# A change to a kernel

A Trainium2 kernel in raw Bass. Each change is traced through the code before it is run; then its result is given, and at the end why.

## The inputs

From the reference program:

~~~python
D_MODEL = 1024
BATCH = 1
SEQ = 128
DEPTH = 2
DEC_BATCH = 1
DEC_SEQ = 256
PAST_LEN = 128
GRID_W = 64
MIX_W = D_MODEL
NA_HEADS = 8
NA_HD = MIX_W // 2 // NA_HEADS
NA_W = NA_HEADS * NA_HD
NA_KH = 8
NA_KW = 16
NA_QCB = 16
NA_KCB = 32
CTX_QBLK = 128
GDN_HEADS = 4
GDN_DK = MIX_W // 2 // GDN_HEADS
GDN_DV = GDN_DK
GDN_W = GDN_HEADS * GDN_DV
CONV_K = 5
GDN_CHUNK = 64
ROPE_BASE = 10000.0
N_GROUPS = 4
EXP_PER_GROUP = 4
N_EXPERTS = N_GROUPS * EXP_PER_GROUP
TOP_K = 2
EXPERT_FF = D_MODEL // 2
EPS = 1e-6
N_IN = 3 * NA_W + 4 * GDN_W + 4 * GDN_HEADS
SPLITS = (NA_W, 2 * NA_W, 3 * NA_W, 3 * NA_W + 3 * GDN_W, 3 * NA_W + 4 * GDN_W, 3 * NA_W + 4 * GDN_W + 2 * GDN_HEADS)
kernel_name = "hybrid_na_gdn_hmoe_diffusion_step"
F32 = jnp.float32
~~~

The reference program's inputs, by name, type and shape:

~~~text
x_prompt: float32 [1, 128, 1024]
x_sample: float32 [1, 256, 1024]
c: float32 [1, 1024]
cache_k: float32 [1, 2, 128, 8, 64]
cache_v: float32 [1, 2, 128, 8, 64]
state_ssm: float32 [1, 2, 2, 4, 128, 128]
c_ctx: float32 [1024]
ada_w: float32 [2, 1024, 6144]
ada_b: float32 [2, 6144]
norm1_g: float32 [2, 1024]
norm2_g: float32 [2, 1024]
w_in: float32 [2, 1024, 3600]
w_out: float32 [2, 1024, 1024]
na_qn_g: float32 [2, 64]
na_kn_g: float32 [2, 64]
na_rpb: float32 [2, 8, 15, 31]
gdn_conv_w: float32 [2, 5, 1536]
gdn_a_log: float32 [2, 2, 4]
gdn_dt_bias: float32 [2, 2, 4]
gdn_norm_g: float32 [2, 128]
moe_w_rg: float32 [2, 1024, 4]
moe_b_rg: float32 [2, 4]
moe_w_re: float32 [2, 1024, 16]
moe_b_re: float32 [2, 16]
moe_w1: float32 [2, 16, 1024, 512]
moe_w3: float32 [2, 16, 1024, 512]
moe_w2: float32 [2, 16, 512, 1024]
~~~

## The kernel

This version passes the check below. Parts that the changes do not touch are left out, as marked.

~~~python
from contextlib import ExitStack
import concourse.bass as bass
import numpy as np
from concourse import mybir
ALU = mybir.AluOpType
ACT = mybir.ActivationFunctionType
F32 = mybir.dt.float32
BF16 = mybir.dt.bfloat16
I32 = mybir.dt.int32
U32 = mybir.dt.uint32
AX = mybir.AxisListType.X
P = 128
D = 1024
KC = D // P
CTX, LAT, PAST = 128, 256, 128
TOK = CTX + LAT
TILES = TOK // P
STREAM = [0, 1, 1]
DEPTH = 2
HEADS, HD = 8, 64
GRID_W, ROWS, NA_KW = 64, LAT // 64, 16
RPB_H, RPB_W = 15, 31
GH, GD = 4, 128
CONV = 5
N_IN = 3600
BA = 4 * GH
EXPERTS, GROUPS, PER = 16, 4, 4
# ... lines 28 to 30 left out
N_ADA, N_WIN, N_OUT = 12, 7, 2
EARLY = 4
# ... lines 33 to 36 left out
MOE_SLOTS = [0, 1, 2, 5, 3, 4]
STRIP, UNITS, QUAD = 32, 3, 4
CAPACITY = STRIP * UNITS
BATCHES = EXPERTS * UNITS // QUAD
UNITS_NA = TILES * HEADS
POINTS = UNITS_NA + 2
RULE_AT = 4
# ... lines 44 to 52 stand in the diff
        "ident": np.eye(P),
        "one": np.ones((P, 1)),
# ... lines 55 to 59 left out
    half = GD // 2
# ... lines 61 to 79 left out
    at, where, cols = 0, {}, []
# ... lines 81 to 86 left out
def pre_slabs():
    out = []
    for l in range(DEPTH):
        ada = [("ada", l, i) for i in range(EARLY, N_ADA)]
# ... lines 91 to 97 left out
    last = POINTS - 3
# ... lines 99 to 109 left out
    last = {r: max(s for s in range(UNITS) if r in quad_experts(s)) for r in range(QUAD)}
# ... lines 111 to 141 left out
    def __call__(self, sem, more=1):
# ... lines 143 to 146 left out
def heads(ap, n):
    return ap.unsqueeze(1).broadcast_to([ap.shape[0], n, ap.shape[1]])
def chunk(step, d):
    return (0, 1 + d, 2 - d)[step]
def flat(a):
    return a.rearrange("p h n -> p (h n)")
def program(nc, x_prompt, x_sample, c, cache_k, cache_v, state_ssm, c_ctx, ada_w, ada_b, norm1_g,
# ... lines 154 to 158 left out
    with ctx:
        def sb(name, shape, dt=F32):
            return ctx.enter_context(nc.sbuf_tensor(name, shape, dt))
        def sem(name):
            return ctx.enter_context(nc.semaphore(name))
        bank = [ctx.enter_context(nc.psum_tensor(f"bank{i}", [P, 512], F32)) for i in range(8)]
        tok_dram = nc.dram_tensor("tok_dram", [TOK, D], F32, kind="Internal").ap()
        raw_dram = nc.dram_tensor("raw_dram", [2, BLOCKS * MATS, BLOCK * BLOCK], F32, kind="Internal").ap()
        inv_dram = nc.dram_tensor("inv_dram", [2, 2, BLOCKS * MATS, BLOCK * BLOCK], F32, kind="Internal").ap()
        expert_dram = nc.dram_tensor("expert_dram", [(1 + OVER) * EXPERTS * CAP, D], F32, kind="Internal").ap()
        const = sb("const", list(tables.shape))
        ring = sb("ring", [P, PRE_SLOTS, SLAB])
# ... lines 171 to 177 left out
        w_ba = sb("w_ba", [P, DEPTH, KC, BA])
        w_rt = sb("w_rt", [P, DEPTH, KC, GROUPS + EXPERTS])
        b_rt = sb("b_rt", [P, DEPTH, GROUPS + EXPERTS])
        head_g = sb("head_g", [P, DEPTH, 2, HD])
        gdn_g = sb("gdn_g", [P, DEPTH, GD])
        gate_c = sb("gate_c", [P, DEPTH, 2, 8])
# ... lines 184 to 190 left out
        def tab(name):
            at, shape = where[name]
            size = int(np.prod(shape))
            flat = const[:, at:at + size]
            if len(shape) == 1:
                return flat
            names = "abcd"[:len(shape)]
            return flat.rearrange(f"p ({' '.join(names)}) -> p {' '.join(names)}",
                                  **{k: int(v) for k, v in zip(names, shape)})
        at_now = [0]
        def take(n, reset=None):
            if reset is not None:
                at_now[0] = reset
            at_now[0] += n
            assert at_now[0] <= ARENA, at_now[0]
            return arena[:, at_now[0] - n:at_now[0]]
# ... lines 207 to 214 left out
        v_sb = take(3 * 512).rearrange("p (t n) -> p t n", t=TILES)
        v_past = take(512)
        qT = take(4 * TOK).rearrange("p (h n) -> p h n", h=4)
        kT = take(4 * 512).rearrange("p (h n) -> p h n", h=4)
# ... lines 219 to 225 stand in the diff
        junk_c = take(768, 15360).rearrange("p (b t n) -> p b t n", b=2, t=TILES)
        CW = 2 + CTX + 2 + 2 + LAT + 2
        CO = CW - 4
        conv_in = take(2 * CW, 16384).rearrange("p (b n) -> p b n", b=2)
# ... lines 230 to 236 stand in the diff
        inv = work[:, 0:3072].rearrange("p (d m n) -> p d m n", d=2, m=MATS)
        inv_t = [work[:, a:a + 768].rearrange("p (m n) -> p m n", m=MATS) for a in (3072, 7168)]
# ... lines 239 to 246 left out
        k_end, state, v_new = by_head(sub_v), by_head(sub_x), by_head(sub_t)
# ... lines 248 to 288 left out
        choice = sm(96).rearrange("p (t c n) -> p t c n", t=TILES, c=2)
# ... lines 290 to 295 stand in the diff
        ada_full, ada_taken = sem("ada_full"), sem("ada_taken")
        slab_in = [sem(f"slab_in{i}") for i in range(PRE_SLOTS)]
        moe_in = [sem(f"moe_in{i}") for i in range(6)]
        c_exp, silu_c_ready = sem("c_exp"), sem("silu_c_ready")
        ss_ready, scale_ready = sem("ss_ready"), sem("scale_ready")
        x_half, x_ready = sem("x_half"), sem("x_ready")
        zn_ready = sem("zn_ready")
        past_in, kv_stored = sem("past_in"), sem("kv_stored")
        bias_in, bias_ready = [sem(f"bias_in{i}") for i in range(2)], sem("bias_ready")
        s_ready = sem("s_ready")
        pv_done, o_na_ready = sem("pv_done"), sem("o_na_ready")
        pads_ready, conv_ready, silu_ready = sem("pads_ready"), sem("conv_ready"), sem("silu_ready")
        gates_x, gates_e, gates_ready = sem("gates_x"), sem("gates_e"), sem("gates_ready")
        sq_ready, qr_ready, gq_normed = sem("sq_ready"), sem("qr_ready"), sem("gq_normed")
        zg_scaled = sem("zg_scaled")
# ... lines 311 to 316 stand in the diff
        og_ready = sem("og_ready")
        tok_stored = sem("tok_stored")
        logits_full, router_x, router_e = sem("logits_full"), sem("router_x"), sem("router_e")
        routed, counted = sem("routed"), sem("counted")
        y_in = [sem(f"y_in{t}") for t in range(TILES)]
        combine_a, combine_b, combine_c = map(sem, ("combine_a", "combine_b", "combine_c"))
        out_stored = sem("out_stored")
        def expert_sems(tag):
# ... lines 325 to 330 left out
            s = {k: sem(f"{tag}_{k}") for k in names}
            s["gathered"] = [sem(f"{tag}_gathered{b}") for b in range(2)]
            s["y_stored"] = [sem(f"{tag}_y_stored{b}") for b in range(2)]
            return s
        es = expert_sems("moe")
        spare = [expert_sems(f"over{l}") for l in range(DEPTH)]
        spare_in = [[sem(f"over{l}_in{i}") for i in range(6)] for l in range(DEPTH)]
# ... lines 338 to 357 left out
        def arrived(eng, *name):
            eng.wait_ge(slab_in[pre_slot[name]], 16 * pre_turn[name])
        PHASES, LOADS, PLACE, TURN, HELD = expert_plan()
        slab_job = {}
        job = {}
        block = ctx.enter_context(nc.Block())
        @block.tensor
        def _(pe):
# ... lines 366 to 381 left out
            def mm(out, lhsT, rhs, start=True, stop=True):
                return nc.tensor.matmul(out, lhsT, rhs, start=start, stop=stop)
# ... lines 384 to 419 left out
            for l in range(DEPTH):
# ... lines 421 to 427 left out
                def gate_rows(which):
                    for s in range(2):
                        for half in range(2):
                            c0 = (2, 5)[which - 1] * KC + 4 * half
# ... lines 432 to 435 left out
                def transposed_norm(which, t0=0, t1=TILES):
                    for t in range(t0, t1):
                        pe.wait_ge(scale_ready, n(scale_ready))
                        for half in range(2):
# ... lines 440 to 443 left out
                            for q in range(4):
                                c0 = (4 * half + q) * P
                                last = mm(b[:, q * P:(q + 1) * P], x[:, t, c0:c0 + P], (diag1, diag2)[which - 1][:, t, :])
                            last.then_inc(for_act if half else for_dve, 1)
                def tile_in(which, t):
                    pe.wait_ge(dve_emptied, job["norm", l, which, t, 0])
                    pe.wait_ge(act_emptied, job["norm", l, which, t, 1])
                transposed_norm(1)
                def token_major(i, t):
# ... lines 453 to 457 left out
                    slab_job["win", l, i] = ("act", jobs["act"])
                def qk_cols(i, t):
                    pe.wait_ge(zn_ready, 6 * l + 3 * i + t + 1)
                    b = act_bank("qkT", l, i, t)
                    tr4(b, (z, z_k)[i][:, t, :]).then_inc(for_act, 1)
                arrived(pe, "win", l, 6)
# ... lines 464 to 470 stand in the diff
                        last = mm(b[:, t * BA:(t + 1) * BA], hT[:, k, t * P:(t + 1) * P], w_ba[:, l, k, :],
                                  k == 0, k == KC - 1)
                last.then_inc(for_dve, 1)
                def conv_cols(f):
                    pe.wait_ge(silu_ready, n(silu_ready))
                    b = act_bank("conv_back", l, f)
                    off = (0, CTX + 4, CTX + 4 + P)
                    for t in range(TILES):
                        last = tr(b[:, t * P:(t + 1) * P], conv_acc[:, f % 2, off[t]:off[t] + P])
                    last.then_inc(for_act, 1)
# ... lines 481 to 488 left out
                def decay_sums(j):
                    pe.wait_ge(decay_rhs, n(decay_rhs))
                    b = act_bank("dt", l, j)
                    mm(b[:], tab(("gt", "lt")[j % 2]), flat(decay_m[:, j % 2])).then_inc(for_act, 1)
                for f in range(12):
# ... lines 494 to 500 left out
                    for k in range(KC):
                        last = mm(b[:, 0:TOK], w[:, k, (f % 4) * P:(f % 4 + 1) * P], hT[:, k, :], k == 0, k == KC - 1)
# ... lines 503 to 505 left out
                        decay_sums(f - 5)
# ... lines 507 to 513 stand in the diff
                        b = act_bank("gT", l, t, s)
                        for h in range(GH):
                            last = tr(b[:, h * P:(h + 1) * P], gq[:, t, s, h, :])
                        last.then_inc(for_act, 1)
                def head_products(t):
                    pe.wait_ge(act_emptied, job["gT", l, t, 0])
                    for pair in range(2):
                        b = dve_bank("kkq", l, t, pair)
                        for i in range(2):
                            h = 2 * pair + i
                            last = mm(b[:, 256 * i:256 * i + 256], gT[:, t, h, 0, :], flat(gT[:, t, h]))
# ... lines 525 to 530 stand in the diff
                head_cols(1)
                token_major(0, 2)
                head_products(1)
                head_cols(2)
                arrived(pe, "win", l, 1)
# ... lines 536 to 551 left out
                tr4(b, k_past).then_inc(for_act, 1)
                units = [(t, h) for t in range(TILES) for h in range(HEADS)]
                def score(u):
                    t, h = units[u]
                    half = slice(64 * (h % 2), 64 * (h % 2) + 64)
                    keys = slice(0, P) if t == 0 else slice(P, 512)
                    b = act_bank("score", l, u)
# ... lines 559 to 566 stand in the diff
                    pe.wait_ge(act_emptied, job["score", l, u])
                    b = act_bank("probs", l, u)
# ... lines 569 to 571 left out
                def weigh(u):
                    t, h = units[u]
                    pe.wait_ge(act_emptied, job["probs", l, u])
# ... lines 575 to 581 left out
                def mixed_cols(ready, count, src, *name):
                    pe.wait_ge(ready, count)
                    tr4(act_bank(*name), src).then_inc(for_act, 1)
                def blocks(i):
# ... lines 586 to 592 stand in the diff
                        for g in (0, 2):
                            i, j = blocks(g), blocks(g + 1)
                            mm(b[j, c], inv[i, 0, m, j], inv_t[0][i, m, 0:BLOCK])
                            last = mm(b[i, c], inv[j, 1, m, i], inv_t[1][j, m, BLOCK:64])
# ... lines 597 to 728 left out
                pe.wait_ge(dve_emptied, job["mod_col", "ada", l, 11])
                gate_rows(1)
                gate_rows(2)
                for j in range(N_OUT):
                    arrived(pe, "wout", l, j)
                    w = wide(pre_slot["wout", l, j])
                    for t in range(TILES):
                        if j == 0:
                            pe.wait_ge(act_emptied, job["og", l, t])
                        b = dve_bank("wout", l, j, t)
                        for k in range(KC):
                            last = mm(b[:], hT[:, k, t * P:(t + 1) * P], w[:, k, :], k == 0, k == KC - 1)
                        last.then_inc(for_dve, 1)
                    slab_job["wout", l, j] = ("dve", jobs["dve"])
                transposed_norm(2, 0, 2)
# ... lines 744 to 749 stand in the diff
                    last.then_inc(logits_full, 1)
# ... lines 751 to 783 left out
                def up(b, j, s_, w):
                    for k in range(KC):
                        for u, (r, _) in enumerate(strips(s_)):
                            at = slice(STRIP * u, STRIP * (u + 1))
                            last = mm(b[at, :], xT_e[:, j, k, at], wide(w[r])[:, k, :], k == 0, k == KC - 1)
                    return last
                def down(half, j, s_, w):
                    for k in range(4):
                        for u, (r, _) in enumerate(strips(s_)):
                            at = slice(STRIP * u, STRIP * (u + 1))
# ... lines 794 to 837 left out
                def run_spare(s, slab_sems, again):
                    with pe.Fori(0, EXPERTS // QUAD) as q:
                        for s_ in range(UNITS):
                            n = q * UNITS + (again * BATCHES + s_)
                            r0 = quad_experts(s_)[0]
# ... lines 843 to 857 left out
                pe.wait_ge(act_emptied, jobs["act"])
# ... lines 859 to 867 left out
        def _(sp):
# ... lines 869 to 872 left out
            sp.dma_start(rows[0:120, 1, :], gdn_conv_w.rearrange("l t (f p) -> (l t f) p", p=P)).then_inc(rows_in, 16)
# ... lines 874 to 879 stand in the diff
                dst = slot(MOE_SLOTS[position]).rearrange("p (o k n) -> p o k n", o=1, k=src.shape[2])
                sp.dma_start(dst, src).then_inc(done, 16)
            def slab_done(name):
                who, no = slab_job[name]
                sp.wait_ge({"dve": for_dve, "act": for_act, "ada": ada_full}[who], no)
            def store_y(s, n, j, row):
                sp.wait_ge(s["y"], n * 2 + 2)
# ... lines 887 to 902 stand in the diff
                    sp.wait_ge(solved, l + 1)
                    for d in range(2):
# ... lines 905 to 922 stand in the diff
                    s = pre_slot[name]
                    if held_before(PRE[l], i):
                        slab_done(held_before(PRE[l], i))
                    elif l:
# ... lines 927 to 941 stand in the diff
                    s = MOE_SLOTS[PLACE[slab]]
# ... lines 943 to 976 left out
            for t in range(TILES):
                sp.wait_ge(x_ready, TILES * (2 * DEPTH - 1) + t + 1)
                dst = y_prompt[0] if t == 0 else y_sample[0, (t - 1) * P:t * P]
                sp.dma_start(dst, x[:, t, :]).then_inc(out_stored, 16)
            sp.wait_ge(out_stored, 16 * TILES)
            sp.wait_ge(kv_stored, 32 * DEPTH)
            sp.wait_ge(state_out, 32 * DEPTH)
            for b in range(2):
                sp.wait_ge(es["y_stored"][b], 16 * DEPTH * BATCHES // 2)
        @block.scalar
        def _(act):
# ... lines 988 to 996 left out
            act.wait_ge(consts_in, 16)
# ... lines 998 to 1014 stand in the diff
                n(ss_ready)
                f((junk1, junk2)[which - 1], x[:, t, half * 512:(half + 1) * 512], ACT.Square,
                  accum_out=ss[:, t, half:half + 1]).then_inc(ss_ready, 1)
            def modulated(l, which, t):
# ... lines 1019 to 1024 left out
                last.then_inc(act_emptied, 1)
            def gate_rows(l, which):
                for s in range(2):
                    dst = gate1[s] if which == 1 else gate2[:, s, :]
                    for half in range(2):
                        b = filled("gate", l, which, s, half)
                        f(dst[:, half * 512:(half + 1) * 512], b[:]).then_inc(act_emptied, 1)
            for l in range(DEPTH):
                for t in range(TILES):
                    if l:
                        act.wait_ge(x_ready, 6 * l - 2 + t)
                    elif t == 0:
                        act.wait_ge(x_in, 32)
# ... lines 1038 to 1041 left out
                def token_tile(which, t):
                    b = filled("win", l, which, t)
                    j = 3 * which + t
                    if which == 2:
                        f(v_sb[:, t, :], b[:]).then_inc(act_emptied, 1)
# ... lines 1047 to 1050 left out
                    f(sq[:, j % 2, :], b[:], ACT.Square).then_inc(act_emptied, 1)
                def qk_cols(which, t):
# ... lines 1053 to 1067 stand in the diff
                act.wait_ge(pads_ready, l + 1)
                def conv_silu(c):
                    act.wait_ge(conv_ready, 12 * l + c + 1)
                    f(conv_acc[:, c % 2, :], conv_acc[:, c % 2, :], ACT.Silu).then_inc(silu_ready, 1)
                def conv_back(c):
                    b = filled("conv_back", l, c)
                    if c < 8:
                        if c >= 2:
                            act.wait_ge(act_emptied, job["conv_back", l, c - 2])
                        for t in range(TILES):
                            last = f(junk_c[:, c % 2, t], b[:, t * P:(t + 1) * P], ACT.Square, accum_out=qss[:, t, c:c + 1])
                        if c == 7:
                            last.then_inc(sq_ready, 1)
                    f(gq[:, :, c // 4, c % 4, :], b[:, 0:TOK].rearrange("p (t n) -> p t n", t=TILES)).then_inc(act_emptied, 1)
                def decay_exp(j):
                    b = filled("dt", l, j)
                    f(flat(decays[:, j % 2, j // 2]), b[:], ACT.Exp).then_inc(act_emptied, 1)
                for c in range(12):
# ... lines 1086 to 1089 left out
                    f(conv_in[:, c % 2, CTX + 6:CTX + 6 + LAT], b[:, CTX:TOK]).then_inc(act_emptied, 1)
# ... lines 1091 to 1096 left out
                    if c == 1:
                        act.wait_ge(gates_x, l + 1)
                        link(f(gabs, gabs, ACT.Exp, scale=-1.0))
                        f(gabs, gabs, ACT.Ln, bias=one)
                        f(beta, ba[:, :, 0:8], ACT.Exp, scale=-1.0)
                        f(ea, gate_c[:, l, 0, :], ACT.Exp).then_inc(gates_e, 1)
                    if c == 5:
                        act.wait_ge(gsum_ready, l + 1)
# ... lines 1105 to 1117 stand in the diff
                token_tile(0, 2)
                head_cols(2)
# ... lines 1120 to 1126 left out
                qk_cols(1, 0)
                token_tile(2, 1)
# ... lines 1129 to 1137 stand in the diff
                    t, h = divmod(u, HEADS)
                    keys = CTX if t == 0 else LAT + PAST
                    b = filled("score", l, u)
                    act.wait_ge(s_ready, 24 * l + u + 1)
                    f(p_sb[:, u % 2, 0:keys], b[:, 0:keys], ACT.Exp, bias=neg_max[:, t, h:h + 1],
                      accum_out=row_sum[:, t, h:h + 1]).then_inc(act_emptied, 1)
                def probs_T(u):
# ... lines 1145 to 1148 left out
                    f(pT[:, u % 2, 0:keys], b[:, 0:keys]).then_inc(act_emptied, 1)
                def mixed_T(name, t, k0):
                    b = filled(name, l, t)
                    f(hT[:, k0:k0 + 4, t * P:(t + 1) * P], b[:].rearrange("p (k n) -> p k n", k=4)).then_inc(act_emptied, 1)
                def rule(k):
                    if k == 5:
# ... lines 1155 to 1158 left out
                        f(flat(o_acc[0]), b[:]).then_inc(act_emptied, 1)
                    elif k == 6:
                        for d in range(2):
# ... lines 1162 to 1165 left out
                            last.then_inc(act_emptied, 1)
# ... lines 1167 to 1179 left out
                for u in range(UNITS_NA):
                    if u + 1 < UNITS_NA:
# ... lines 1182 to 1189 stand in the diff
                gate_rows(l, 1)
# ... lines 1191 to 1201 left out
                for t in range(TILES):
                    for half in range(2):
                        b = filled("tok", l, t, half)
                        f(tok_sb[:, t, half * 512:(half + 1) * 512], b[:]).then_inc(act_emptied, 1)
# ... lines 1206 to 1245 left out
        def _(dve):
# ... lines 1247 to 1257 left out
            def tt(out, a, b, op=ALU.mult):
                return vec.tensor_tensor(out, a, b, op)
# ... lines 1260 to 1302 left out
            def ada_col(slab):
                _, layer, i = slab
                b = filled("mod_col", *slab)
                tt(mods[:, layer, 4 * i:4 * i + 4, :], b[:, 0:8].rearrange("p (q s) -> p q s", s=2),
                   over(cols[:, 0, 48 * layer + 4 * i:48 * layer + 4 * i + 4], 2), ALU.add).then_inc(dve_emptied, 1)
# ... lines 1308 to 1318 left out
            for l in range(DEPTH):
                mod = mods[:, l]
                plan = mixing_plan([name for name in PRE[l][EARLY if l == 0 else 0:] if name[0] == "ada"])
                def point(p):
                    _, rows_, cols_ = plan[p]
# ... lines 1324 to 1327 left out
                def modulated(which):
                    shift, scale = ((0, 1), (3, 4))[which - 1]
                    for t in range(TILES):
                        s = STREAM[t]
                        b = filled("norm", l, which, t, 0)
                        for k in range(4):
                            last = ts(hT[:, k, t * P:(t + 1) * P], b[:, k * P:(k + 1) * P],
                                      mod[:, scale * KC + k, s:s + 1], mod[:, shift * KC + k, s:s + 1],
                                      ALU.mult, ALU.add)
                        last.then_inc(dve_emptied, 1)
# ... lines 1338 to 1344 stand in the diff
                link(tt(ga, ba[:, :, 8:16], heads(gate_c[:, l, 1, :], TILES), ALU.add))
# ... lines 1346 to 1364 left out
                for c in range(12):
                    acc, src = conv_acc[:, c % 2, :], conv_in[:, c % 2, :]
                    dve.wait_ge(act_emptied, job["conv", l, c])
                    if c >= 2:
                        dve.wait_ge(for_act, job["conv_back", l, c - 2])
# ... lines 1370 to 1383 left out
                def qk_norm(j):
                    which, t = divmod(j, 3)
                    dst = (z, z_k)[which][:, t, :]
                    dst3 = dst.rearrange("p (h n) -> p h n", h=HEADS)
                    dve.wait_ge(act_emptied, job["win", l, which, t])
                    link(vec.reduce_sum(hss[:, j % 2, :], sq[:, j % 2, :].rearrange("p (h n) -> p h n", h=HEADS), AX))
                    inverse_root(hr[:, j % 2, :], hss[:, j % 2, :], 1.0 / HD)
                    link(tt(dst3, dst3, over(hr[:, j % 2, :], HD)))
                    stt(dst3, dst3, (HD ** -0.5, 1.0)[which], heads(head_g[:, l, which, :], HEADS),
                        ALU.mult, ALU.mult).then_inc(zn_ready, 1)
                def head_products(t):
# ... lines 1395 to 1408 left out
                    ts(n_exp[:, :, GH * t:GH * t + GH], gexp[:, :, 0, GH * t:GH * t + GH], -1.0).then_inc(raw_ready, 1)
                def substitution():
# ... lines 1411 to 1414 left out
                    link(vec.memset(sub_v[0:n_rows, 0:BLOCK * BLOCK:BLOCK + 1], 1.0))
                    for j in range(BLOCK - 2, 0, -1):
                        m = BLOCK - 1 - j
                        below = v3[:, 0:j, j + 1:BLOCK]
                        part = sub_x[0:n_rows, 0:j * m].rearrange("p (j m) -> p j m", j=j)
# ... lines 1420 to 1427 stand in the diff
                head_products(1)
                qk_norm(2)
                vec.memset(sub_v[32:64], 0.0)
# ... lines 1431 to 1437 stand in the diff
                    keys = CTX if t == 0 else LAT + PAST
                    dve.wait_ge(for_act, job["score", l, u])
# ... lines 1440 to 1662 left out
                for t in range(TILES + 1):
# ... lines 1664 to 1667 left out
                    if t:
                        dve.wait_ge(combine_c, 3 * l + t)
                        tt(x[:, t - 1, :], x[:, t - 1, :], y_first[:, t - 1, :], ALU.add).then_inc(x_ready, 1)
        @block.gpsimd
        def _(pool):
# ... lines 1673 to 1677 left out
            def tt(out, a, b, op=ALU.mult):
                return gp.tensor_tensor(out, a, b, op)
            pool.wait_ge(consts_in, 16)
            for l in range(DEPTH):
                if l:
                    pool.wait_ge(x_ready, 6 * l)
                pool.dma_start(k_past, cache_k[0, l].rearrange("s h d -> s (h d)")).then_inc(past_in, 16)
# ... lines 1685 to 1687 left out
                def decay_rows(j):
# ... lines 1689 to 1691 left out
                    tt(decay_m[:, d], heads(incl[d], GH), over(decay[:, t, 4 * d:4 * d + 4], P)).then_inc(decay_rhs, 1)
                def decay_masks(j):
                    t, d = divmod(j, 2)
                    pool.wait_ge(act_emptied, job["dt", l, j])
                    tt(decays[:, d, t], decays[:, d, t], heads(incl[d], GH)).then_inc(decay_kept, 1)
# ... lines 1697 to 1699 left out
                for j in range(6):
# ... lines 1701 to 1711 stand in the diff
                    if t:
# ... lines 1713 to 1715 left out
                        cos_, sin_ = (tab(k)[:, t - 1].unsqueeze(1).broadcast_to([P, 8, 2, 32]) for k in ("cos", "sin"))
# ... lines 1717 to 1721 left out
                        ins = tt(x2, turn[:, 2], turn[:, 0], ALU.add)
                    ins.then_inc(gq_normed, 1)
                pool.wait_ge(qr_ready, l + 1)
                pool.wait_ge(act_emptied, job["conv_back", l, 7])
                for t in range(TILES):
# ... lines 1727 to 1732 stand in the diff
                    tt(zg_t, zg_t, heads(gdn_g[:, l, :], GH)).then_inc(zg_scaled, 1)
                pool.wait_ge(zn_ready, 6 * l + 4)
# ... lines 1735 to 1743 stand in the diff
                        if step:
                            pool.wait_ge(for_dve, job["kv", l, step - 1, d])
# ... lines 1746 to 1758 stand in the diff
                pool.wait_ge(tok_stored, 48 * (l + 1))
                first, end = l * BATCHES, (l + 1) * BATCHES
                for n_ in range(first, end):
# ... lines 1762 to 1767 left out
                    pool.indirect_dma_start(
                        out=x_e[:, n_ % 2, :], out_offset=None, in_=tok_dram,
                        in_offset=bass.IndirectOffsetOnAxis(ap=idx[:, c_:c_ + 1], axis=0)).then_inc(es["gathered"][n_ % 2], 16)
# ... lines 1771 to 1819 left out
    for i, shape in enumerate(_OUTS):
# ... lines 1821 to 1824 left out
~~~

## The check

Each version is built for the chip and then run in the instruction-level simulator with its race detector on. The run must end, and the outputs must be finite and agree with the reference within bounds. A version can fail by a data race, a semaphore race, a deadlock, NaN or inf, wrong values, a read of memory that it has not written, or a refusal by the build. The simulator fills memory that was never written with NaN and refuses most reads of bytes that still belong to an earlier tile.

## Change 1, to the kernel above

~~~diff
--- before.py
+++ after.py
@@ -44,9 +44,10 @@
 BLOCK = 32
 BLOCKS = P // BLOCK
 MATS = TILES * GH
-N_SMALL = 3 * DEPTH + 7
+N_FIRST, N_SMALL = DEPTH + 2, 2 * DEPTH + 5
+BIAS_ROWS = ROWS + 2
 N_SCRAP = 1040
-ARENA = 19968
+ARENA = 20992
 def constants():
     t = np.arange(P)
     parts = {
@@ -219,7 +220,6 @@
         turn = take(1536, 11264).rearrange("p (b h a n) -> p b h a n", b=3, h=8, a=2)
         diag1 = take(TILES * P, 11264).rearrange("p (t n) -> p t n", t=TILES)
         junk1 = take(512)
-        bias = take(2 * 1024, 13312).rearrange("p (b h n) -> p b h n", b=2, h=4)
         z_k = take(3 * 512, 13312).rearrange("p (t n) -> p t n", t=TILES)
         sq = take(1024, 15360).rearrange("p (b n) -> p b n", b=2)
         p_sb = take(768, 15360).rearrange("p (b n) -> p b n", b=2)
@@ -230,7 +230,8 @@
         conv_acc = take(2 * CO).rearrange("p (b n) -> p b n", b=2)
         decay_m = take(1024, 18432).rearrange("p (b h n) -> p b h n", b=2, h=GH)
         weighed = take(2 * MATS * P, 16384).rearrange("p (d m n) -> p d m n", d=2, m=MATS)
-        k_past = take(512)
+        k_past = take(512, 14848)
+        bias = [take(4 * BIAS_ROWS * GRID_W, at).rearrange("p (h r n) -> p h r n", h=4, r=BIAS_ROWS) for at in (19456, 13312)]
         junk_g = k_past.rearrange("p (h n) -> p h n", h=GH)
         gate1 = [take(1024, 9728), take(1024, 12288)]
         work = ring[:, 0:3, :].rearrange("p s n -> p (s n)")
@@ -290,6 +291,7 @@
         chosen, place, shifted = smt(16), smt(16), smt(16)
         pair_f, t1 = sm(8), sm(1)
         consts_in, rows_in, weights_in, x_in = map(sem, ("consts_in", "rows_in", "weights_in", "x_in"))
+        gates_in = sem("gates_in")
         dve_step, act_step, pool_step = map(sem, ("dve_step", "act_step", "pool_step"))
         for_dve, dve_emptied = sem("for_dve"), sem("dve_emptied")
         for_act, act_emptied = sem("for_act"), sem("act_emptied")
@@ -311,6 +313,7 @@
         decay_rhs, decay_kept, gsum_ready, gexp_ready = map(sem, ("decay_rhs", "decay_kept", "gsum_ready", "gexp_ready"))
         raw_ready, raw_out, raw_in = sem("raw_ready"), sem("raw_out"), sem("raw_in")
         solved, solved_out, solved_in, zeroed = map(sem, ("solved", "solved_out", "solved_in", "zeroed"))
+        solved_t_in = sem("solved_t_in")
         pool_scaled = sem("pool_scaled")
         state_in, state_out = sem("state_in"), sem("state_out")
         osq_ready = sem("osq_ready")
@@ -464,7 +467,7 @@
                 for t in range(TILES):
                     tile_in(1, t)
                     token_major(6, t)
-                pe.wait_ge(weights_in, 16 * N_SMALL)
+                pe.wait_ge(gates_in, 16 * N_FIRST)
                 b = dve_bank("ba", l)
                 for t in range(TILES):
                     for k in range(KC):
@@ -507,7 +510,6 @@
                     if f >= 2:
                         conv_cols(f - 2)
                 conv_cols(10)
-                conv_cols(11)
                 def head_cols(t):
                     pe.wait_ge(gq_normed, 3 * l + t + 1)
                     for s in (1, 0):
@@ -525,6 +527,7 @@
                         last.then_inc(for_dve, 1)
                 arrived(pe, "win", l, 0)
                 token_major(0, 0)
+                conv_cols(11)
                 head_cols(0)
                 token_major(0, 1)
                 head_products(0)
@@ -559,8 +562,9 @@
                     last = mm(b[:, 0:keys.stop - keys.start], qT[half, h // 2, t * P:(t + 1) * P],
                               kT[half, h // 2, keys], True, t == 0)
                     if t:
-                        pe.wait_ge(bias_ready, 4 * l + 2 * (t - 1) + h // 4 + 1)
-                        last = mm(b[:, 0:LAT], tab("flip"), bias[:, h // 4, h % 4, :], False, True)
+                        pe.wait_ge(bias_ready, 2 * l + h // 4 + 1)
+                        r0 = BIAS_ROWS - ROWS if t == 1 else 0
+                        last = mm(b[:, 0:LAT], tab("flip"), flat(bias[h // 4][:, h % 4, r0:r0 + ROWS, :]), False, True)
                     last.then_inc(for_act, 1)
                 def probs_cols(u):
                     t, h = units[u]
@@ -586,7 +590,8 @@
                     return slice(BLOCK * i, BLOCK * (i + 1))
                 low, high = slice(0, 64), slice(64, P)
                 def pairs_first():
-                    pe.wait_ge(solved_in, 16 * 14 * (l + 1))
+                    pe.wait_ge(solved_in, 16 * 8 * (l + 1))
+                    pe.wait_ge(solved_t_in, 16 * 6 * (l + 1))
                     b = dve_bank("y5", l)
                     for m in range(MATS):
                         c = blocks(m)
@@ -744,6 +749,7 @@
                 pe.wait_ge(ada_taken, jobs["ada"])
                 def logits(t):
                     tile_in(2, t)
+                    pe.wait_ge(weights_in, 16 * N_SMALL)
                     for k in range(KC):
                         last = mm(bank[3][:, t * 20:(t + 1) * 20], hT[:, k, t * P:(t + 1) * P], w_rt[:, l, k, :],
                                   k == 0, k == KC - 1)
@@ -874,6 +880,24 @@
             sp.dma_start(rows[0:8, 2, :], c_ctx.rearrange("(k p) -> k p", p=P)).then_inc(rows_in, 16)
             sp.dma_start(rows[8:16, 2, :], c.rearrange("b (k p) -> (b k) p", p=P)).then_inc(rows_in, 16)
             sp.dma_start(const[:], tables).then_inc(consts_in, 16)
+            sp.dma_start(x[:, 0, :], x_prompt[0]).then_inc(x_in, 16)
+            sp.dma_start(x[:, 1:3, :], x_sample.rearrange("b (t p) n -> p (b t) n", p=P)).then_inc(x_in, 16)
+            def spread(out, vector, done):
+                sp.dma_start(out, vector.unsqueeze(0).broadcast_to([P] + list(vector.shape))).then_inc(done, 16)
+            def gate_weights():
+                spread(gate_c[:, :, 0, :], gdn_a_log.rearrange("l d h -> l (d h)"), gates_in)
+                spread(gate_c[:, :, 1, :], gdn_dt_bias.rearrange("l d h -> l (d h)"), gates_in)
+                for l in range(DEPTH):
+                    sp.dma_start(w_ba[:, l], w_in[l].rearrange("(k p) n -> p k n", p=P)[:, :, N_IN - BA:N_IN]).then_inc(gates_in, 16)
+            def small_weights():
+                spread(head_g[:, :, 0, :], na_qn_g, weights_in)
+                spread(head_g[:, :, 1, :], na_kn_g, weights_in)
+                spread(gdn_g[:], gdn_norm_g, weights_in)
+                spread(b_rt[:, :, 0:4], moe_b_rg, weights_in)
+                spread(b_rt[:, :, 4:20], moe_b_re, weights_in)
+                for l in range(DEPTH):
+                    sp.dma_start(w_rt[:, l, :, 0:4], moe_w_rg[l].rearrange("(k p) n -> p k n", p=P)).then_inc(weights_in, 16)
+                    sp.dma_start(w_rt[:, l, :, 4:20], moe_w_re[l].rearrange("(k p) n -> p k n", p=P)).then_inc(weights_in, 16)
             EXPERT_W = [w.rearrange("l e (k p) n -> p (l e) k n", p=P) for w in (moe_w1, moe_w3, moe_w2)]
             def put(position, m, e, done):
                 src = EXPERT_W[m][:, bass.ds(e, 1)]
@@ -887,16 +911,23 @@
                 dst = expert_dram.rearrange("(b r) n -> r b n", r=P)[:, bass.ds(row, 1)]
                 sp.dma_start(dst, y_e[:, j, :].unsqueeze(1)).then_inc(s["y_stored"][j], 16)
             for l in range(DEPTH):
+                def bias_rows(half):
+                    for row in range(2):
+                        for h in range(4):
+                            at = ((l * HEADS + 4 * half + h) * RPB_H + 5 - row) * RPB_W + NA_KW - GRID_W
+                            src = bass.AP(na_rpb.tensor, at, [[1, GRID_W], [RPB_W, BIAS_ROWS], [1, GRID_W]])
+                            sp.dma_start(bias[half][row * GRID_W:(row + 1) * GRID_W, h], src).then_inc(bias_in[half], 16)
                 def blocks_out():
-                    for t in range(TILES):
-                        sp.wait_ge(raw_ready, 3 * l + t + 1)
+                    for ts_ in ((0, 1), (2,)):
+                        sp.wait_ge(raw_ready, 3 * l + ts_[-1] + 1)
                         for d in range(2):
                             for b in range(BLOCKS):
                                 at = slice(BLOCK * b, BLOCK * (b + 1))
-                                r = MATS * b + GH * t
-                                sp.dma_start(raw_dram[d, r:r + GH].rearrange("m (j i) -> j m i", j=BLOCK),
-                                             inv[at, d, GH * t:GH * t + GH, at]).then_inc(raw_out, 16)
-                    sp.wait_ge(raw_out, 16 * 24 * (l + 1))
+                                m = slice(GH * ts_[0], GH * ts_[-1] + GH)
+                                r = slice(MATS * b + m.start, MATS * b + m.stop)
+                                sp.dma_start(raw_dram[d, r].rearrange("m (j i) -> j m i", j=BLOCK),
+                                             inv[at, d, m, at]).then_inc(raw_out, 16)
+                    sp.wait_ge(raw_out, 16 * 16 * (l + 1))
                     sp.dma_start(sub_v[0:48], raw_dram[0]).then_inc(raw_in, 16)
                     sp.dma_start(sub_x[64:112], raw_dram[1]).then_inc(raw_in, 16)
                 def blocks_back():
@@ -905,18 +936,14 @@
                         rows_ = slice(64 * d, 64 * d + 48)
                         for w, src in enumerate(((sub_v, sub_t), (sub_t, sub_v))[d]):
                             sp.dma_start(inv_dram[d, w], src[rows_]).then_inc(solved_out, 16)
-                    for d in range(2):
-                        sp.dma_start(state[:, d], state_ssm[0, l, d].rearrange("h k v -> k h v")).then_inc(state_in, 16)
                     sp.wait_ge(solved_out, 64 * (l + 1))
-                    sp.wait_ge(zeroed, 2 * (l + 1))
                     for d in range(2):
                         for b in range(BLOCKS):
                             at = slice(BLOCK * b, BLOCK * (b + 1))
-                            src = [inv_dram[d, w, MATS * b:MATS * (b + 1)].rearrange("m (j i) -> j m i", j=BLOCK) for w in range(2)]
-                            sp.dma_start(inv[at, d, :, at], src[0]).then_inc(solved_in, 16)
-                            if b != (3, 0)[d]:
-                                c0 = BLOCK * (b % 2)
-                                sp.dma_start(inv_t[d][at, :, c0:c0 + BLOCK], src[1]).then_inc(solved_in, 16)
+                            src = inv_dram[d, 0, MATS * b:MATS * (b + 1)].rearrange("m (j i) -> j m i", j=BLOCK)
+                            sp.dma_start(inv[at, d, :, at], src).then_inc(solved_in, 16)
+                    for d in range(2):
+                        sp.dma_start(state[:, d], state_ssm[0, l, d].rearrange("h k v -> k h v")).then_inc(state_in, 16)
                 for i, name in enumerate(PRE[l]):
                     if l and i == 0:
                         sp.wait_ge(y_in[TILES - 1], 32 * l)
@@ -927,15 +954,21 @@
                         sp.wait_ge(es["y_full"], 2 * BATCHES * l)
                     kind, layer, j = name
                     weights = {"ada": ada_w, "win": w_in, "wout": w_out}[kind]
-                    if (l, i) == (0, EARLY):
-                        sp.dma_start(x[:, 0, :], x_prompt[0]).then_inc(x_in, 16)
-                        sp.dma_start(x[:, 1:3, :], x_sample.rearrange("b (t p) n -> p (b t) n", p=P)).then_inc(x_in, 16)
                     src = weights[layer].rearrange("(k p) n -> p k n", p=P)[:, :, j * 512:(j + 1) * 512]
                     sp.dma_start(wide(s), src).then_inc(slab_in[s], 16)
+                    if name == ("win", 0, 3):
+                        gate_weights()
+                    if name == ("win", l, 5):
+                        bias_rows(0)
+                        if l == 0:
+                            small_weights()
                     if name == ("win", l, 2):
                         blocks_out()
                     if i == len(PRE[l]) - N_OUT - len([a for a in PRE[l][EARLY if l == 0 else 0:] if a[0] == "ada"]):
                         blocks_back()
+                        sp.wait_ge(act_emptied, job["qkT", l, 1, 2])
+                        sp.wait_ge(kv_stored, 32 * (l + 1))
+                        bias_rows(1)
                 def load(slab):
                     put(PLACE[slab], slab[1], l * EXPERTS + slab[0], moe_in[PLACE[slab]])
                 for slab, _ in LOADS[0:6]:
@@ -998,17 +1031,6 @@
             one = one_col
             act.wait_ge(dve_emptied, job["cols",])
             f(silu_c[:], cols[:, 2, 0:16], ACT.Exp, scale=-1.0).then_inc(c_exp, 1)
-            arrived(act, "ada", 0, 0)
-            for l in range(DEPTH):
-                act.dma_start(w_ba[:, l], w_in[l].rearrange("(k p) n -> p k n", p=P)[:, :, N_IN - BA:N_IN]).then_inc(weights_in, 16)
-                act.dma_start(w_rt[:, l, :, 0:4], moe_w_rg[l].rearrange("(k p) n -> p k n", p=P)).then_inc(weights_in, 16)
-                act.dma_start(w_rt[:, l, :, 4:20], moe_w_re[l].rearrange("(k p) n -> p k n", p=P)).then_inc(weights_in, 16)
-            for dst, src in (
-                    (b_rt[:, :, 0:4], moe_b_rg), (b_rt[:, :, 4:20], moe_b_re),
-                    (head_g[:, :, 0, :], na_qn_g), (head_g[:, :, 1, :], na_kn_g), (gdn_g[:], gdn_norm_g),
-                    (gate_c[:, :, 0, :], gdn_a_log.rearrange("l d h -> l (d h)")),
-                    (gate_c[:, :, 1, :], gdn_dt_bias.rearrange("l d h -> l (d h)"))):
-                act.dma_start(dst, src.unsqueeze(0).broadcast_to([P] + list(src.shape))).then_inc(weights_in, 16)
             def squares(l, which, t, half):
                 if n.seen.get(ss_ready.name):
                     act.wait_ge(ss_ready, n.seen[ss_ready.name])
@@ -1053,15 +1075,6 @@
                     b = filled("qkT", l, which, t)
                     dst = (qT, kT)[which]
                     f(dst[:, :, t * P:(t + 1) * P], b[:].rearrange("p (h n) -> p h n", h=4)).then_inc(act_emptied, 1)
-                def bias_lot(lot):
-                    t, h4 = 1 + lot // 2, lot % 2
-                    for row in range(2):
-                        q_row = 2 * (t - 1) + row
-                        for h in range(4):
-                            at = ((l * HEADS + 4 * h4 + h) * RPB_H + 7 - q_row) * RPB_W + NA_KW - GRID_W
-                            src = bass.AP(na_rpb.tensor, at, [[1, GRID_W], [RPB_W, ROWS], [1, GRID_W]])
-                            dst = bias[row * GRID_W:(row + 1) * GRID_W, h4, h, :].rearrange("p (r n) -> p r n", r=ROWS)
-                            act.dma_start(dst, src).then_inc(bias_in[h4], 16)
                 for t in range(TILES):
                     b = filled("win", l, 6, t)
                     f(zg[:, t, :], b[:], ACT.Silu).then_inc(act_emptied, 1)
@@ -1105,13 +1118,13 @@
                         f(gexp, gexp, ACT.Exp).then_inc(gexp_ready, 1)
                 conv_back(10)
                 conv_silu(11)
-                conv_back(11)
                 def head_cols(t):
                     for s in (1, 0):
                         b = filled("gT", l, t, s)
                         f(gT[:, t, :, 1 - s, :], b[:].rearrange("p (h n) -> p h n", h=GH)).then_inc(act_emptied, 1)
-                act.wait_ge(act_emptied, job["conv_back", l, 11])
+                act.wait_ge(act_emptied, job["conv_back", l, 10])
                 token_tile(0, 0)
+                conv_back(11)
                 head_cols(0)
                 token_tile(0, 1)
                 head_cols(1)
@@ -1129,9 +1142,6 @@
                 qk_cols(1, 1)
                 token_tile(2, 2)
                 qk_cols(1, 2)
-                act.wait_ge(kv_stored, 32 * (l + 1))
-                bias_lot(0)
-                bias_lot(1)
                 b = filled("past", l)
                 f(kT[:, :, TOK:512], b[:].rearrange("p (h n) -> p h n", h=4)).then_inc(act_emptied, 1)
                 def probs(u):
@@ -1182,8 +1192,6 @@
                         probs(u + 1)
                     rule(u - 1 - RULE_AT)
                     probs_T(u)
-                    if u in (10, 14):
-                        bias_lot(2 + (u - 10) // 4)
                     if u > 2 and u % 8 == 2:
                         mixed_T("o_na", u // 8 - 1, 0)
                 mixed_T("o_na", 2, 0)
@@ -1338,7 +1346,7 @@
                 token_scales(l, 1, 0, TILES)
                 modulated(1)
                 if l == 0:
-                    dve.wait_ge(weights_in, 16 * N_SMALL)
+                    dve.wait_ge(gates_in, 16 * N_FIRST)
                 b = filled("ba", l)
                 vec.tensor_copy(ba, b[:, 0:48].rearrange("p (t n) -> p t n", t=TILES)).then_inc(dve_emptied, 1)
                 dve.wait_ge(dve_emptied, job["ba", l])
@@ -1420,8 +1428,12 @@
                         link(tt(part, v3[:, 0:j, j:j + 1].broadcast_to([n_rows, j, m]),
                                 v3[:, j:j + 1, j + 1:BLOCK].broadcast_to([n_rows, j, m])))
                         link(tt(below, below, part, ALU.add))
+                        if j == BLOCK // 2:
+                            qk_norm(5)
                     vec.tensor_copy(t3_, v3.rearrange("p j i -> p i j")).then_inc(solved, 1)
                 dve.wait_ge(gexp_ready, l + 1)
+                if l == 0:
+                    dve.wait_ge(weights_in, 16 * N_SMALL)
                 qk_norm(0)
                 head_products(0)
                 qk_norm(1)
@@ -1431,7 +1443,6 @@
                 head_products(2)
                 qk_norm(3)
                 qk_norm(4)
-                qk_norm(5)
                 substitution()
                 def maxima(u):
                     t, h = divmod(u, HEADS)
@@ -1701,11 +1712,10 @@
                     if j + 2 < 6:
                         decay_rows(j + 2)
                     decay_masks(j)
-                def mask_bias(lot):
-                    h4 = lot % 2
-                    pool.wait_ge(bias_in[h4], 128 * (2 * l + lot // 2 + 1))
-                    lot_bias = bias[:, h4].rearrange("p h (r n) -> p (h r) n", r=ROWS)
-                    tt(lot_bias, lot_bias, heads(tab("window"), 4 * ROWS), ALU.add).then_inc(bias_ready, 1)
+                def mask_bias(half):
+                    pool.wait_ge(bias_in[half], 128 * (l + 1))
+                    rows_ = bias[half].rearrange("p h r n -> p (h r) n")
+                    tt(rows_, rows_, heads(tab("window"), 4 * BIAS_ROWS), ALU.add).then_inc(bias_ready, 1)
                 def lengths_and_turn(t):
                     qk = gq[:, t, 0:2].rearrange("p s h d -> p (s h) d")
                     ins = tt(qk, qk, over(qr[:, t, :], GD))
@@ -1727,6 +1737,8 @@
                     lengths_and_turn(t)
                 for d in range(2):
                     gp.memset(inv_t[d], 0.0).then_inc(zeroed, 1)
+                if l == 0:
+                    pool.wait_ge(weights_in, 16 * N_SMALL)
                 for t in range(TILES):
                     pool.wait_ge(act_emptied, job["win", l, 6, t])
                     zg_t = zg[:, t, :].rearrange("p (h n) -> p h n", h=GH)
@@ -1735,9 +1747,7 @@
                 pool.dma_start(new_k[0, l].rearrange("s h d -> s (h d)"), z_k[:, 0, :]).then_inc(kv_stored, 16)
                 pool.wait_ge(act_emptied, job["win", l, 2, 0])
                 pool.dma_start(new_v[0, l].rearrange("s h d -> s (h d)"), v_sb[:, 0, :]).then_inc(kv_stored, 16)
-                pool.wait_ge(kv_stored, 32 * (l + 1))
                 mask_bias(0)
-                mask_bias(1)
                 def keys_at_end(step):
                     for d in range(2):
                         t = chunk(step, d)
@@ -1746,13 +1756,19 @@
                         tt(k_end[:, d], gq[:, t, 1], over(gexp[:, d, 2, GH * t:GH * t + GH], GD)).then_inc(pool_scaled, 1)
                 pool.wait_ge(gexp_ready, l + 1)
                 pool.wait_ge(solved_out, 64 * (l + 1))
+                pool.wait_ge(zeroed, 2 * (l + 1))
+                for d in range(2):
+                    for b in range(BLOCKS):
+                        if b != (3, 0)[d]:
+                            at, c0 = slice(BLOCK * b, BLOCK * (b + 1)), BLOCK * (b % 2)
+                            src = inv_dram[d, 1, MATS * b:MATS * (b + 1)].rearrange("m (j i) -> j m i", j=BLOCK)
+                            pool.dma_start(inv_t[d][at, :, c0:c0 + BLOCK], src).then_inc(solved_t_in, 16)
                 keys_at_end(0)
+                mask_bias(1)
                 keys_at_end(1)
                 for d in range(2):
                     pool.wait_ge(dve_emptied, job["kv", l, 0, d])
                     pool.dma_start(new_state[0, l, d].rearrange("h k v -> k h v"), state_c[:, d]).then_inc(state_out, 16)
-                mask_bias(2)
-                mask_bias(3)
                 for t in range(TILES):
                     pool.wait_ge(act_emptied, job["tok", l, t, 1])
                     pool.dma_start(tok_dram[t * P:(t + 1) * P, :], tok_sb[:, t, :]).then_inc(tok_stored, 16)
~~~

### Trace

1. Hunks in order.
- Constants: N_FIRST=4, N_SMALL=9, BIAS_ROWS=6, ARENA 20992.
- Arena: `bias` becomes two buffers at 19456 and 13312; `k_past` (and `junk_g`) moves to 14848.
- New semaphores `gates_in` and `solved_t_in`.
- PE: `ba` waits `gates_in`; `conv_cols(11)` moves after `token_major(0, 0)`; the bias wait and slice change; `pairs_first` gets two waits; `logits` waits `weights_in`.
- SP: x is loaded early; gate and small weights and bias rows are added; `blocks_out` is grouped; `blocks_back` is cut down, with state loaded last.
- ACT: weight and bias DMAs are removed; `conv_back(11)` moves.
- DVE: waits change; `qk_norm(5)` goes inside `substitution`.
- Pool: masks by half, a `weights_in` wait, and the six inv_t DMAs.

2. Arena. ROWS=4, so one bias half is 4*6*64=1536. Half 0 is 19456..20992, exactly ARENA. Half 1 is 13312..14848, exactly `z_k`. `k_past` is 14848..15360, below `sq` at 15360. `decay_m` and `weighed` end at 19456. The growth is 4096 bytes per partition; other tensors' shapes are left out, so no total can be formed.

3. Does `k_past` meet a live neighbour? It is loaded at layer start, for l=1 after `x_ready` 6, when the last combine has read its inputs. Until "past" is transposed, the printed users nearby are `z_k` and bias half 1, which end at 14848, and `sq` and `junk_c`, which start at 15360. `junk_g` later uses words that the old bias held live to the last score, so no printed buffer shares that period. Takes at lines 207 to 214 are unseen.

4. Half 1 over `z_k`. Readers are the PE transposes, DVE's in-place norm and the `new_k` DMA. SP runs `sp.wait_ge(act_emptied, job["qkT", l, 1, 2])`, which follows the last PE transpose and the last norm, then `kv_stored` 32*(l+1), which covers the store. Both precede `bias_rows(1)`. `job` is filled by the tensor block, traced first. The overlap is ordered.

5. Half 0 in layer 1 must follow layer 0's PE reads. SP has already passed `y_in[TILES - 1]` at 32, downstream of all layer 0 scores.

6. Bias values. Old RPB row: 7-q_row+r, with q_row=2(t-1)+row. New: 5-row+r'. For t=1, r0=2 gives 7-row+r; for t=2, r0=0 gives 5-row+r, matching 7-(2+row)+r. The smallest start, l=0, h=0, row=1, is 4*31+16-64=76, not negative. The largest RPB row touched is 10 of 15. The source [64,6,64] equals the destination slice. The matmul operand is [P,4,64], flattened to 256 columns. The mask broadcasts over 24 rows and depends only on the column.

7. Bias counts. Two rows times four heads is 8 DMAs, 128 per half per layer, equal to `128 * (l + 1)`. Pool increments `bias_ready` half 0 then half 1, and PE waits `2 * l + h // 4 + 1`: 1 for u=8, 2 for u=12, 3 and 4 in layer 1. Correct.

8. Weights. `gates_in` gets 2 spreads plus 2 w_ba, 4 = N_FIRST. `weights_in` gets 5 spreads plus 4 w_rt, 9 = 2*2+5. ACT reads `gate_c` after `gates_x`, raised by DVE behind its `gates_in` wait. `head_g` and `b_rt` on DVE, `gdn_g` on Pool and `w_rt` on PE each have a `weights_in` wait before the first printed read. x is counted 32 in `x_in` as before.

9. Can PE stall on `gates_in` while SP cannot issue win 3? SP's slab waits concern earlier holders of the slot; the early ada slabs and win 6 are finished by PE before `ba`. The exact slot table is unseen. Small weights come after win 5, which DVE's conv loop needs anyway before its new wait.

10. `conv_cols(11)`. PE bank order is win(0,0), conv_back 11, gT; ACT consumes in that same order. ACT's wait drops to conv_back 10, but junk_c, which `sq` overlays, is written only for c<8, so 10 covers it. The v part for head 3 lands before gT is emptied.

11. `blocks_out`. First trip: raw_ready 3l+2, m=0:8, r=12b..12b+8; second: 3l+3, m=8:12. Two groups, two directions, four blocks: 16 DMAs, as the `16 * 16 * (l + 1)` wait says. The shapes [32,8,32] agree on both sides.

12. `blocks_back`. SP issues 8 DMAs, Pool 3+3=6; `pairs_first` waits 16*8 and 16*6. Pool waits `solved_out` 64*(l+1) before reading inv_dram, and `zeroed` before overwriting its memsets. The Trainium skill's DMA page says queue placement does not order dependent DMAs; these semaphores do. State overlays `sub_x` and loads after `solved`. `k_end` overlays `sub_v`, whose store is covered by `solved_out`.

13. `qk_norm(5)` inside substitution at j=16. Now `zn_ready` 6l+6 needs `raw_in`. Is there a cycle? `raw_in` needs `raw_ready` 3, raised before `qk_norm(3)`, and SP's own steps. The three raw products do not need z_k tile 2 transposed. SP waits `solved` first and only then qkT, and DVE finishes without SP's later steps. The norm's printed scratch, `hss` and `hr`, is apart from v3 and part; each surrounding substitution write is linked. No cycle shows.

14. Pool against PE. Pool's `mask_bias(1)` comes before `keys_at_end(1)`, which needs a PE rule product. Half 1 needs SP's qkT wait, and qkT is before unit 0 on PE. PE's score(12) therefore gets half 1 without needing keys_at_end(1). `solved_t_in` is issued before any bias 1 wait. SP delays later ada and wout slabs past qkT, yet their printed consumers come in or after the units.

15. Removed waits. ACT's and Pool's `kv_stored` waits are gone. ACT overwrites `v_sb` later; the order runs SP `kv_stored`, bias_in[1], bias_ready, PE score, ACT. Pool inherits it through bias_in[1]. The removed `arrived(act, ...)` only delayed DMAs.

16. Weighing. No printed line gives a fault. The riskiest new access is the half 1 bias write over `z_k`, closed by the qkT and `kv_stored` waits on SP. What remains is unseen aliasing, slot order and the 4 KiB of growth. The forecast is that the version will pass.

Verdict before the run: it passes the check (chance of passing: 80 in 100).

### Result

The version passed the check. It also gave the right result on a Trainium2 chip.

## Why change 1 passed

A near version failed with a data race:

~~~text
RaceCondition: Single-core race (core 0)
WRITE(ring) without proper synchronization with prior op WRITE(ring) which is Pool instruction #36, but this WRITE is only synchronized with Pool instructions through #35. The current op is SDMA packets on SWDGE queue 0 (qPoolDynamic) engines 0,1,2,3,4,5,6,7,8,9,10,11,12,13,14,15 (#4 on engine 0).
Prior Instruction I-14513 :  PL Memset out=[dt.float32@ring_set+3072:[[20480, 128], [1, 768]]] mode=Const constant=0  update:S[zeroed]++1
[cut]
~~~

From that version to this one:

~~~diff
--- before.py
+++ after.py
@@ -314,4 +314,5 @@
         raw_ready, raw_out, raw_in = sem("raw_ready"), sem("raw_out"), sem("raw_in")
         solved, solved_out, solved_in, zeroed = map(sem, ("solved", "solved_out", "solved_in", "zeroed"))
+        solved_t_in = sem("solved_t_in")
         pool_scaled = sem("pool_scaled")
         state_in, state_out = sem("state_in"), sem("state_out")
@@ -590,5 +591,6 @@
                 low, high = slice(0, 64), slice(64, P)
                 def pairs_first():
-                    pe.wait_ge(solved_in, 16 * 14 * (l + 1))
+                    pe.wait_ge(solved_in, 16 * 8 * (l + 1))
+                    pe.wait_ge(solved_t_in, 16 * 6 * (l + 1))
                     b = dve_bank("y5", l)
                     for m in range(MATS):
@@ -1755,4 +1757,5 @@
                 pool.wait_ge(gexp_ready, l + 1)
                 pool.wait_ge(solved_out, 64 * (l + 1))
+                pool.wait_ge(zeroed, 2 * (l + 1))
                 for d in range(2):
                     for b in range(BLOCKS):
@@ -1760,5 +1763,5 @@
                             at, c0 = slice(BLOCK * b, BLOCK * (b + 1)), BLOCK * (b % 2)
                             src = inv_dram[d, 1, MATS * b:MATS * (b + 1)].rearrange("m (j i) -> j m i", j=BLOCK)
-                            pool.dma_start(inv_t[d][at, :, c0:c0 + BLOCK], src).then_inc(solved_in, 16)
+                            pool.dma_start(inv_t[d][at, :, c0:c0 + BLOCK], src).then_inc(solved_t_in, 16)
                 keys_at_end(0)
                 mask_bias(1)
~~~

The easiest place to break is the hand-over of `inv_t`. Pool clears both parts with `gp.memset(inv_t[d], 0.0).then_inc(zeroed, 1)`, and DMAs then fill 32-column blocks inside them. Before the change, SP issued those DMAs behind its own `sp.wait_ge(zeroed, 2 * (l + 1))`. The change removes that line and moves the six DMAs to Pool, the queue that also issued the memsets.

Program order on Pool does not cover this. The near version lacks `pool.wait_ge(zeroed, 2 * (l + 1))`. Its message names the Memset at `ring_set+3072`, 768 long, which is `inv_t[0]`, as Pool #36. The DMA write on `qPoolDynamic` is synchronized only through #35. The waits on `gexp_ready` and `solved_out` did not order it after that memset.

The deciding rule comes from the message. The Trainium skill's GPSIMD reference agrees: completion gates whatever waits on the instruction's semaphore. Here both memsets raise `zeroed`, so 2 per layer means both are complete. The DMAs can issue only afterwards.

The two versions also differ in `solved_t_in`. The near version let SP and Pool DMAs share `solved_in` at a total of 14. The message does not mention that, so whether it alone would fail is not run. In the passing version the counts are 8 and 6, and `pairs_first` waits for both.

The trace in hindsight. The forecast was right. Step 12 decided it: it names `zeroed` as the wait between the memsets and Pool's DMAs, though it does not say that Pool's own order would fail without it.

Step 6 is false in "The largest RPB row touched is 10 of 15". Row 10 is only the largest base row. For l=0, h=0, row=0 the last element is 5*31-48+63+5*31+63=388, in RPB row 12, still inside 15 rows. Its "depends only on the column" has no printed support, since the window table is left out.

Steps 2, 3, 9, 13 and 14 rest partly on left-out lines: the space total, arena users, slot order and PE order. The result settles the fit, the termination and the absence of a reported race for this version.

To carry over. When DMAs are moved onto the queue of the engine that initialised their destination, check that the wait on the initialising instruction's completion semaphore moves with them. Program order on Pool does not replace it.
